# A change to a kernel

A Trainium2 kernel in Tile. Each change is traced through the code before it is run; then its result is given, and at the end why.

## The reference

~~~python
import numpy as np
def setup_inputs():
    B, S, D = 8, 8192, 512
    return {
        "x": np.random.randn(B, S, D).astype(np.float32),
        "lengths": np.random.randint(16, S, size=(B,)).astype(np.int64),
        "w": np.random.randn(D, D).astype(np.float32),
    }
def reference(x, lengths, w):
    B, S, D = x.shape
    pos = np.arange(S)[None, :, None]
    mask = (pos < lengths[:, None, None]).astype(np.float32)
    masked = x * mask
    cs = np.cumsum(masked, axis=1)
    midpoints = (lengths // 2).clip(0)
    b_idx = np.arange(B)
    mid_features = cs[b_idx, midpoints, :]
    return np.matmul(mid_features[:, None, :], w).squeeze(1).astype(np.float32)
import numpy as _np_drawn
_drawn = setup_inputs
def setup_inputs():
    _np_drawn.random.seed(118111574)
    return _drawn()
~~~

## The kernel

This version passes the check below.

~~~python
from contextlib import ExitStack, contextmanager
import concourse.bass as bass
import concourse.tile as tile
from concourse import mybir
from concourse._compat import with_exitstack
from concourse.ordered_engine_set import OrderedEngineSet
F32 = mybir.dt.float32
I32 = mybir.dt.int32
BF16 = mybir.dt.bfloat16
ALU = mybir.AluOpType
ds = bass.ds
P = 128
@with_exitstack
def kernel_body(
    ctx: ExitStack,
    tc: tile.TileContext,
    x: bass.AP,
    lengths: bass.AP,
    w: bass.AP,
    out: bass.AP,
):
    nc = tc.nc
    ctx.enter_context(nc.allow_non_contiguous_dma(reason="lengths"))
    B, S, D = x.shape
    G = 4
    BLK = P * G
    BLIND = 2
    NS = 3
    PER = 2 * NS
    ROUNDS = -(-(B * S // 2 // BLK - BLIND - 1) // PER)
    ITEMS = BLIND + ROUNDS * PER
    KC = D // P
    PARTS = [(256, 0, 2, 4), (128, 1, 4, 4), (64, 3, 4, 2)]
    CUTS = [0, 2, 3, 4]
    WT = G * B
    RR = -(-B // NS)
    xf = x.rearrange("b s d -> (b s) d")
    lens_words = lengths.tensor.reshape([B]).bitcast(I32).ap().rearrange("(o t) -> o t", o=1)
    ctx.enter_context(
        tc.tile_critical(sync_engine=mybir.EngineType.Pool, no_gpsimd_drain=True)
    )
    def sb(name, shape, dt=F32):
        return ctx.enter_context(nc.sbuf_tensor(name, shape, dt))
    def ps(name, shape):
        return ctx.enter_context(nc.psum_tensor(name, shape, F32))
    def sem(name):
        return tc.alloc_semaphore(name)
    first = sb("first", [P, BLIND, G, D])
    xt = sb("xt", [P, NS, 2, G, D])
    last = sb("last", [P, G, D])
    rem = sb("rem", [P, NS, G, D])
    wt = sb("wt", [P, KC, D])
    lens1 = sb("lens1", [1, 2 * NS * RR], I32)
    len_f = sb("len_f", [1, B])
    len_i = sb("len_i", [P, B], I32)
    ones = sb("ones", [1, P])
    zero = sb("zero", [1, P])
    idle = sb("idle", [P, P])
    tick = sb("tick", [P, 1], BF16)
    special = sb("special", [P, B])
    one8 = sb("one8", [P, B])
    cnt, blocks, has, usual, begin = [sb(n, [P, B + (n == "begin")], I32 if n in ("cnt", "blocks") else F32)
                                      for n in ("cnt", "blocks", "has", "usual", "begin")]
    K = S // 2 // BLK
    steps = sb("steps", [1, B, K], I32)
    above = sb("above", [1, B, K])
    usual1, begin1 = [sb(n + "1", [1, B + (n == "begin")]) for n in ("usual", "begin")]
    step_c = sb("step_c", [1, B - 1])
    step_a = sb("step_a", [1, B - 1])
    item = sb("item", [P, ITEMS], I32)
    item_a = sb("item_a", [1, ITEMS], I32)
    since = sb("since", [P, B + 1, ITEMS])
    part_a = sb("part_a", [1, ITEMS, B - 1])
    sum_a = sb("sum_a", [1, ITEMS])
    addr = sb("addr", [1, ITEMS], I32)
    row_last = sb("row_last", [1, 1], I32)
    cur_first = sb("cur_first", [P, BLIND, B])
    cur = sb("cur", [P, NS, 2, B])
    e_last = sb("e_last", [P, B])
    cap = sb("cap", [P, B, G], I32)
    pid = sb("pid", [P, 1], I32)
    m4 = sb("m4", [P, 1], I32)
    sh = sb("sh", [P, 1], I32)
    bits = sb("bits", [P, G], I32)
    thr_i = sb("thr_i", [P, 2], I32)
    thr = sb("thr", [P, G], I32)
    table = sb("table", [P, max(B * (WT + 1), NS * RR * WT)])
    cur_rem = sb("cur_rem", [P, NS, WT])
    fold_i = sb("fold_i", [P, B], I32)
    fold = sb("fold", [P, B])
    s_sb = sb("s_sb", [P, D])
    t_sb = sb("t_sb", [P, KC, 32])
    o_sb = [sb(f"o_sb{h}", [B, D // 2]) for h in range(2)]
    s_ps = ps("s_ps", [P, D])
    t_ps = ps("t_ps", [P, D])
    o_ps = ps("o_ps", [P, D])
    n_ps = ps("n_ps", [P, D])
    idle_ps = ps("idle_ps", [P, D])
    s_done, s_free, s_full = [[sem(f"{n}{k}") for k in range(NS)] for n in ("done", "free", "full")]
    s_rdone, s_rfree, s_rem = [[sem(f"{n}{q}") for q in range(NS)] for n in ("rdone", "rfree", "rem")]
    s_last = [sem(f"last{h}") for h in range(len(CUTS) - 1)]
    s_first = [sem(f"first{b}") for b in range(BLIND)]
    s_w, s_len1, s_out = sem("w"), sem("len1"), sem("out")
    s_pool, s_dve, s_pe, s_act = sem("pool"), sem("dve"), sem("pe"), sem("act")
    def take(eng, s, n):
        eng.wait_ge(s, n).then_inc(s, -n)
    def pairs(eng, n, body, k=0, most=NS):
        if k < most:
            with eng.If_cmp(n, 2 * k + 1, "IS_GE"):
                body(k)
                pairs(eng, n, body, k + 1, most)
    def rounds_of(eng, n, least):
        assert all((i + PER - 1) * 43 >> 8 == -(-i // PER) for i in range(ITEMS))
        to = eng.alloc_register(f"{eng.engine.name}_rounds")
        eng.reg_alu(to, n, PER - 1, ALU.add)
        eng.reg_alu(to, to, 43, ALU.mult)
        eng.reg_alu(to, to, 8, ALU.logical_shift_right)
        eng.reg_alu(to, to, least, ALU.max)
        return eng.snap(to, min_val=least, max_val=ROUNDS)
    def less(eng, n, by):
        eng.reg_alu(n, n, by, ALU.subtract)
        eng.reg_alu(n, n, 0, ALU.max)
    DVE_SEL, DVE_ADDR, DVE_N, DVE_FIRST, DVE_MASK, DVE_ALL = 2, 15, 6, 32, 49, 58
    DVE_LAST = DVE_ALL + 6
    PE_ALL, PE_SUM, PE_OUT = 2, 3, 4
    nc.sync.dma_start(out=lens1[:, :2 * B], in_=lens_words).then_inc(s_len1, 16)
    nc.scalar.dma_start(out=wt[:], in_=w.rearrange("(p kc) d -> p kc d", kc=KC)).then_inc(s_w, 16)
    for b in range(BLIND):
        nc.sync.dma_start(
            out=first[:, b], in_=xf[b * S:b * S + BLK].rearrange("(p g) d -> p g d", g=G)
        ).then_inc(s_first[b], 16)
    block = nc.Block(no_gpsimd_drain=True)
    block.__enter__()
    @contextmanager
    def ending(eng, name, hint):
        eng.br(name)
        with nc.body(name, valid_engines=OrderedEngineSet([eng.engine])):
            yield
            eng.br(f"{name}_end").branch_hint(hint)
        nc.switch_bb(f"{name}_end")
    def rows(eng, at, base, offset, count):
        eng.reg_alu(at, base, offset, ALU.add)
        return xf[ds(eng.snap(at), count)]
    @block.sync
    def _(sp):
        hint = sp.mark_branch_hint_location()
        off, left, apart = [sp.alloc_register(f"sp_{n}") for n in ("off", "left", "apart")]
        at = [sp.alloc_register(f"sp_at{i}") for i in range(2)]
        facts = [sp.alloc_register(f"sp_fact{i}") for i in range(2)]
        sp.reg_mov(off, BLIND + 2)
        def load(k):
            take(sp, s_free[k], 1)
            def block(h, n=1):
                to = xt[:, k].rearrange("p h g d -> p (h g) d")[:, h * G:(h + n) * G]
                sp.dma_start(
                    out=to, in_=xf[ds(sp.snap(at[h]), n * BLK)].rearrange("(p g) d -> p g d", g=n * G)
                ).then_inc(s_full[k], 16)
            sp.reg_alu(apart, at[1], at[0], ALU.subtract)
            with sp.If_cmp(left, 2 * k + 2, "IS_GE"):
                with sp.If_cmp(apart, BLK, "IS_EQ"):
                    block(0, 2)
                    sp.sem_inc(s_full[k], 16)
                with sp.Else():
                    block(0)
                    block(1)
            with sp.Else():
                block(0)
                sp.sem_inc(s_full[k], 16)
            if k == NS - 1:
                sp.wait_ge(s_dve, DVE_ALL)
            sp.load(at, addr[:, ds(sp.snap(off, min_val=BLIND + 2, max_val=ITEMS - 2), 2)])
            sp.reg_alu(off, off, 2, ALU.add)
            sp.reg_alu(off, off, ITEMS - 2, ALU.min)
        sp.wait_ge(s_dve, DVE_ADDR)
        sp.load([left] + at, addr[:, BLIND - 1:BLIND + 2])
        with sp.Fori(0, rounds_of(sp, left, 1)):
            pairs(sp, left, load)
            less(sp, left, PER)
        sp.wait_ge(s_dve, DVE_ALL)
        sp.load([facts[0]], addr[:, :1])
        sp.load([facts[1]], row_last[:])
        with sp.If_cmp(facts[0], 1, "IS_GE"):
            from_rows = xf[ds(sp.snap(facts[1]), BLK)].rearrange("(p g) d -> p g d", g=G)
            for h, (a, b) in enumerate(zip(CUTS, CUTS[1:])):
                sp.dma_start(out=last[:, a:b], in_=from_rows[:, a:b]).then_inc(s_last[h], 16)
        with ending(sp, "sp_last", hint):
            sp.wait_ge(s_dve, DVE_LAST)
            sp.dma_start(out=out[:, :D // 2], in_=o_sb[0][:]).then_inc(s_out, 16)
    @block.scalar
    def _(act):
        hint = act.mark_branch_hint_location()
        alu = act.reg_alu
        base, at, t = [act.alloc_register(f"act_{n}") for n in ("base", "at", "t")]
        words = [act.alloc_register(f"act_n{i}") for i in range(2 * NS)]
        pair, top = act.alloc_register("act_pair"), 2 * NS * (RR - 1)
        some = act.alloc_register("act_some")
        act.reg_mov(base, 0)
        act.reg_mov(pair, 0)
        act.reg_mov(some, B)
        act.memzero(lens1[:, 2 * B:])
        for q in range(NS):
            act.memzero(rem[:, q]).then_inc(s_rfree[q], 1)
        act.wait_ge(s_len1, 16)
        with act.Fori(0, RR):
            act.load(words, lens1[:, ds(act.snap(pair, min_val=0, max_val=top), 2 * NS)])
            def rest(q):
                n = words[2 * q]
                alu(t, n, 1, ALU.logical_shift_right)
                alu(t, t, 1, ALU.add)
                alu(n, t, n, ALU.min)
                take(act, s_rfree[q], 1)
                for count, start, step, g in PARTS:
                    alu(t, n, count, ALU.bitwise_and)
                    with act.If_cmp(t, 1, "IS_GE"):
                        alu(t, n, ~(2 * count - 1), ALU.bitwise_and)
                        act.dma_start(
                            out=rem[start::step, q, :g],
                            in_=rows(act, at, base, t, count).rearrange("(p g) d -> p g d", g=g),
                        ).then_inc(s_rem[q], 16)
                    with act.Else():
                        act.sem_inc(s_rem[q], 16)
                alu(at, n, ~63, ALU.bitwise_and)
                alu(at, at, base, ALU.add)
                alu(t, n, 63, ALU.bitwise_and)
                def load_last(count):
                    to = rem[3::4, q, 2:] if count > 32 else rem[3:4 * count:4, q, 2:3]
                    act.dma_start(
                        out=to,
                        in_=xf[ds(act.snap(at), count)].rearrange("(g p) d -> p g d", g=to.shape[1]),
                    ).then_inc(s_rem[q], 16)
                with act.If_cmp(t, 33, "IS_GE"):
                    load_last(64)
                with act.Else():
                    with act.If_cmp(t, 17, "IS_GE"):
                        load_last(32)
                    with act.Else():
                        with act.If_cmp(t, 1, "IS_GE"):
                            load_last(16)
                        with act.Else():
                            act.sem_inc(s_rem[q], 16)
                alu(base, base, S, ALU.add)
            for q in range(NS):
                if q < B - NS * (RR - 1):
                    rest(q)
                else:
                    with act.If_cmp(some, q + 1, "IS_GE"):
                        rest(q)
            less(act, some, NS)
            alu(pair, pair, 2 * NS, ALU.add)
            alu(pair, pair, top, ALU.min)
        with ending(act, "act_last", hint):
            act.wait_ge(s_pe, PE_OUT)
            for j in range(2):
                copy = act.copy(out=o_sb[1][:, j * P:(j + 1) * P], in_=o_ps[64 + 32 * j:64 + 32 * j + B, :P])
            copy.then_inc(s_act, 1)
            act.wait_ge(s_act, 1)
            act.dma_start(out=out[:, D // 2:], in_=o_sb[1][:]).then_inc(s_out, 16)
    @block.gpsimd
    def _(pool):
        for a, b, one in ((0, BLIND, 2), (BLIND, B - 1, 1), (B - 1, B, 2)):
            pool.iota(steps[:, a:b], pattern=[[0, b - a], [2 * BLK, K]], base=one * 2 * BLK - 2,
                      channel_multiplier=0)
        pool.iota(item[:], pattern=[[1, ITEMS]], base=0, channel_multiplier=0)
        pool.iota(item_a[:], pattern=[[BLK, ITEMS]], base=BLK - BLIND * BLK, channel_multiplier=0)
        pool.iota(pid[:], pattern=[[0, 1]], base=0, channel_multiplier=1)
        pool.iota(thr_i[:], pattern=[[P, 2]], base=0, channel_multiplier=1)
        pool.iota(fold_i[:], pattern=[[-1, B]], base=128, channel_multiplier=1).then_inc(s_pool, 1)
        for k in range(NS):
            pool.sem_inc(s_free[k], 1)
        pool.memset(tick[:], 1.0)
        pool.memset(idle[:], 1.0).then_inc(s_pool, 1)
    @block.vector
    def _(dve):
        done = 0
        hint = dve.mark_branch_hint_location()
        def step(do, *args, **kw):
            nonlocal done
            if done:
                dve.wait_ge(s_dve, done)
            do(*args, **kw).then_inc(s_dve, 1)
            done += 1
        def shape(ap, *to):
            return ap.to_broadcast(to)
        step(dve.memset, ones[:], 1.0)
        step(dve.memset, zero[:], 0.0)
        assert done == DVE_SEL
        step(dve.memset, one8[:], 1.0)
        step(dve.memset, step_c[:], float(S))
        step(dve.memset, step_c[:, BLIND - 1:BLIND], float(S - BLK))
        dve.wait_ge(s_len1, 16)
        step(dve.tensor_copy, out=len_f[:], in_=lens1[:, :2 * B:2])
        assert done == DVE_N, done
        def sinces(begin, a, b):
            parts = begin.shape[0]
            step(dve.tensor_tensor, out=since[:parts, 1:B, a:b],
                 in0=shape(item[:parts, a:b].unsqueeze(1), parts, B - 1, b - a),
                 in1=shape(begin[:, 1:B].unsqueeze(2), parts, B - 1, b - a), op=ALU.is_ge)
        def addresses(a, b):
            step(dve.tensor_tensor, out=part_a[:, a:b],
                 in0=since[:1, 1:B, a:b].rearrange("p b i -> p i b"),
                 in1=shape(step_a[:].unsqueeze(1), 1, b - a, B - 1), op=ALU.mult)
            step(dve.tensor_reduce, out=sum_a[:, a:b], in_=part_a[:, a:b], axis=mybir.AxisListType.X, op=ALU.add)
            step(dve.tensor_tensor, out=addr[:, a:b], in0=item_a[:, a:b], in1=sum_a[:, a:b], op=ALU.add)
        dve.wait_ge(s_pool, 1)
        step(dve.tensor_tensor, out=above[:], in0=shape(lens1[:, :2 * B:2].unsqueeze(2), 1, B, K), in1=steps[:],
             op=ALU.is_ge)
        step(dve.tensor_reduce, out=usual1[:], in_=above[:], axis=mybir.AxisListType.X, op=ALU.add)
        step(dve.tensor_tensor_scan, out=begin1[:, 1:], data0=one8[:1], data1=usual1[:],
             initial=float(BLIND), op0=ALU.mult, op1=ALU.add)
        step(dve.tensor_scalar, out=addr[:, 1:2], in0=begin1[:, B:], scalar1=float(-BLIND), scalar2=None, op0=ALU.add)
        step(dve.scalar_tensor_tensor, out=step_a[:], in0=usual1[:, :B - 1], scalar=float(-BLK), in1=step_c[:],
             op0=ALU.mult, op1=ALU.add)
        sinces(begin1, BLIND, BLIND + PER)
        addresses(BLIND, BLIND + PER)
        assert done == DVE_ADDR, done
        step(dve.memset, special[:], 0.0)
        step(dve.memset, special[:, :BLIND], 1.0)
        step(dve.memset, special[:, B - 1:], 1.0)
        step(dve.memset, since[:, :1], 1.0)
        step(dve.memset, since[:, B:], 0.0)
        step(dve.memset, cur_first[:], 0.0)
        step(dve.memset, bits[:], 256)
        step(dve.memset, thr[:], 0)
        step(dve.memset, table[:], 0.0)
        dve.wait_ge(s_pe, 1)
        step(dve.tensor_copy, out=len_i[:], in_=n_ps[:, :B])
        step(dve.tensor_scalar, out=cnt[:], in0=len_i[:], scalar1=1, scalar2=None, op0=ALU.logical_shift_right)
        step(dve.tensor_scalar, out=cnt[:], in0=cnt[:], scalar1=1, scalar2=None, op0=ALU.add)
        step(dve.tensor_tensor, out=cnt[:], in0=cnt[:], in1=len_i[:], op=ALU.min)
        step(dve.tensor_scalar, out=blocks[:], in0=cnt[:], scalar1=9, scalar2=None, op0=ALU.logical_shift_right)
        step(dve.scalar_tensor_tensor, out=has[:], in0=blocks[:], scalar=1.0, in1=special[:],
             op0=ALU.is_ge, op1=ALU.mult)
        step(dve.tensor_copy, out=cur_first[:].rearrange("p k b -> p (k b)")[:, ::B + 1], in_=has[:, :BLIND])
        step(dve.tensor_copy, out=addr[:, :1], in_=has[:1, B - 1:])
        assert done == DVE_FIRST, done
        step(dve.tensor_tensor, out=usual[:], in0=blocks[:], in1=has[:], op=ALU.subtract)
        step(dve.tensor_tensor_scan, out=begin[:, 1:], data0=one8[:], data1=usual[:],
             initial=float(BLIND), op0=ALU.mult, op1=ALU.add)
        sinces(begin, 0, ITEMS)
        step(dve.tensor_tensor, out=cur[:].rearrange("p k h b -> p b (k h)"), in0=since[:, :B, BLIND:BLIND + PER],
             in1=since[:, 1:, BLIND:BLIND + PER], op=ALU.subtract)
        step(dve.tensor_scalar, out=m4[:], in0=pid[:], scalar1=3, scalar2=None, op0=ALU.bitwise_and)
        step(dve.tensor_scalar, out=pid[:], in0=pid[:], scalar1=1, scalar2=None, op0=ALU.bitwise_and)
        step(dve.tensor_scalar, out=sh[:], in0=m4[:], scalar1=1, scalar2=None, op0=ALU.is_gt)
        step(dve.tensor_scalar, out=sh[:], in0=sh[:], scalar1=1, scalar2=None, op0=ALU.add)
        step(dve.tensor_tensor, out=sh[:], in0=sh[:], in1=pid[:], op=ALU.mult)
        step(dve.tensor_tensor, out=bits[:], in0=bits[:], in1=shape(sh[:], P, G),
             op=ALU.logical_shift_right)
        step(dve.tensor_scalar, out=m4[:], in0=m4[:], scalar1=3, scalar2=None, op0=ALU.is_equal)
        step(dve.tensor_tensor, out=bits[:, 2:], in0=bits[:, 2:], in1=shape(m4[:], P, 2),
             op=ALU.subtract)
        step(dve.tensor_scalar, out=thr_i[:], in0=thr_i[:], scalar1=2, scalar2=None,
             op0=ALU.logical_shift_right)
        step(dve.tensor_tensor, out=thr[:, 2:], in0=thr_i[:], in1=shape(m4[:], P, 2), op=ALU.mult)
        tab = table[:, :B * (WT + 1)].rearrange("p (b q) -> p b q", b=B)
        step(dve.tensor_tensor, out=cap[:], in0=shape(cnt[:].unsqueeze(2), P, B, G),
             in1=shape(bits[:].unsqueeze(1), P, B, G), op=ALU.bitwise_and)
        step(dve.tensor_tensor, out=tab[:, :, 0:G * B:B], in0=cap[:],
             in1=shape(thr[:].unsqueeze(1), P, B, G), op=ALU.is_gt)
        rests = table[:, :NS * RR * WT].rearrange("p (r q w) -> p r q w", q=NS, w=WT)
        step(dve.tensor_copy, out=cur_rem[:], in_=rests[:, 0])
        assert done == DVE_MASK, done
        addresses(BLIND + PER, ITEMS)
        step(dve.tensor_scalar, out=row_last[:], in0=blocks[:1, B - 1:], scalar1=BLK,
             scalar2=(B - 1) * S - BLK, op0=ALU.mult, op1=ALU.add)
        step(dve.memset, t_ps[:, :P], 0.0)
        step(dve.memset, e_last[:], 0.0)
        step(dve.memset, e_last[:, B - 1:], 1.0)
        step(dve.tensor_scalar, out=fold_i[:], in0=fold_i[:], scalar1=31, scalar2=None,
             op0=ALU.bitwise_and)
        step(dve.tensor_scalar, out=fold[:], in0=fold_i[:], scalar1=0, scalar2=None,
             op0=ALU.is_equal)
        assert done == DVE_ALL, done
        dve.wait_ge(s_dve, done)
        left, at, of, some = [dve.alloc_register(f"dve_{n}") for n in ("left", "at", "of", "some")]
        dve.load([left], addr[:, 1:2])
        dve.reg_mov(at, BLIND + PER)
        dve.reg_mov(of, 1)
        dve.reg_mov(some, B - NS)
        with dve.Fori(1, rounds_of(dve, left, RR)):
            less(dve, left, PER)
            def weights(k):
                take(dve, s_done[k], 1)
                here = ds(dve.snap(at, min_val=BLIND + PER, max_val=ITEMS - PER) + 2 * k, 2)
                dve.tensor_tensor(
                    out=cur[:, k], in0=since[:, :B, here].rearrange("p b h -> p h b"),
                    in1=since[:, 1:, here].rearrange("p b h -> p h b"), op=ALU.subtract,
                ).then_inc(s_free[k], 1)
            for k in range(NS):
                pairs(dve, left, weights, k, k + 1)
                with dve.If_cmp(some, k + 1, "IS_GE"):
                    take(dve, s_rdone[k], 1)
                    dve.tensor_copy(
                        out=cur_rem[:, k],
                        in_=rests[:, ds(dve.snap(of, min_val=1, max_val=RR - 1), 1), k].rearrange("p o w -> p (o w)"),
                    ).then_inc(s_rfree[k], 1)
            less(dve, some, NS)
            dve.reg_alu(at, at, PER, ALU.add)
            dve.reg_alu(at, at, ITEMS - PER, ALU.min)
            dve.reg_alu(of, of, 1, ALU.add)
            dve.reg_alu(of, of, RR - 1, ALU.min)
        dve.wait_ge(s_pe, PE_ALL)
        for h in range(2):
            step(dve.tensor_copy, out=s_sb[:, 2 * P * h:2 * P * (h + 1)], in_=s_ps[:, 2 * P * h:2 * P * (h + 1)])
        dve.wait_ge(s_pe, PE_SUM)
        for h in range(2):
            step(dve.transpose, out=t_sb[:, 2 * h:2 * h + 2].rearrange("p k c -> p (k c)"),
                 in_=t_ps[:, :P].rearrange("p (c k) -> p k c", k=KC)[:, 2 * h:2 * h + 2])
        with ending(dve, "dve_last", hint):
            dve.wait_ge(s_pe, PE_OUT)
            for j in range(2):
                step(dve.tensor_copy, out=o_sb[0][:, j * P:(j + 1) * P], in_=o_ps[32 * j:32 * j + B, :P])
        assert done == DVE_LAST, done
    @block.tensor
    def _(pe):
        def add(j, weights, rows):
            return pe.matmul(s_ps[32 * j:32 * j + B], lhsT=weights, rhs=rows,
                             start=False, stop=False, skip_group_check=True,
                             tile_position=(0, 32 * j))
        def add_column(j, weights, row):
            return pe.matmul(t_ps[32 * j:32 * j + B, :P], lhsT=weights, rhs=row[:, P * j:P * (j + 1)],
                             start=False, stop=False, skip_group_check=True,
                             tile_position=(0, 32 * j))
        def keep_busy(n=1):
            for _ in range(n):
                pe.matmul(idle_ps[:], lhsT=idle[:], rhs=idle[:, :1].to_broadcast((P, D)), start=True, stop=True)
        def tell():
            pe.matmul(idle_ps[:1, :1], lhsT=tick[:], rhs=tick[:], start=True,
                      stop=True).then_inc(s_pe, 1)
        pe.addr_align(256, offset=80, max_nops=0)
        hint = pe.mark_branch_hint_location()
        pe.wait_ge(s_dve, DVE_SEL)
        pe.matmul(s_ps[:], lhsT=zero[:], rhs=zero[:, :1].to_broadcast((1, D)), start=True,
                  stop=False, skip_group_check=True)
        pe.wait_ge(s_dve, DVE_N)
        pe.matmul(n_ps[:, :B], lhsT=ones[:], rhs=len_f[:], start=True, stop=True).then_inc(s_pe, 1)
        pe.wait_ge(s_pool, 2)
        keep_busy()
        left, some, has_last = [pe.alloc_register(f"pe_{n}") for n in ("left", "some", "has")]
        pe.wait_ge(s_dve, DVE_FIRST)
        pe.load([has_last, left], addr[:, :2])
        pe.reg_mov(some, B)
        rounds = rounds_of(pe, left, RR)
        for b in range(BLIND):
            keep_busy(b)
            pe.wait_ge(s_first[b], 16)
            for j in range(G):
                add(j, cur_first[:, b], first[:, b, j])
        BUSY = [3, 1, 0]
        pe.wait_ge(s_dve, DVE_MASK)
        with pe.Fori(0, rounds):
            def add_pair(k):
                keep_busy(BUSY[k])
                take(pe, s_full[k], 32)
                with pe.If_cmp(left, 2 * k + 2, "IS_GE"):
                    for j in range(G):
                        add(j, cur[:, k, 1], xt[:, k, 1, j])
                for j in range(G):
                    mm = add(j, cur[:, k, 0], xt[:, k, 0, j])
                mm.then_inc(s_done[k], 1)
            for k in range(NS):
                pairs(pe, left, add_pair, k, k + 1)
                with pe.If_cmp(some, k + 1, "IS_GE"):
                    take(pe, s_rem[k], 16 * (len(PARTS) + 1))
                    for j in range(G):
                        mm = add(j, cur_rem[:, k, j * B:(j + 1) * B], rem[:, k, j])
                    mm.then_inc(s_rdone[k], 1)
            less(pe, left, PER)
            less(pe, some, NS)
        tell()
        def add_last(h):
            pe.wait_ge(s_last[h], 16)
            for g in range(CUTS[h], CUTS[h + 1]):
                for j in range(4):
                    mm = add_column(j, e_last[:], last[:, g])
            return mm
        def fold_half(h):
            pe.wait_ge(s_dve, DVE_ALL + 1 + h)
            for j in range(2 * h, 2 * h + 2):
                mm = add_column(j, fold[:], s_sb)
            return mm
        with pe.If_cmp(has_last, 1, "IS_GE"):
            add_last(0)
            fold_half(0)
            add_last(1)
            fold_half(1)
            add_last(2).then_inc(s_pe, 1)
        with pe.Else():
            fold_half(0)
            fold_half(1).then_inc(s_pe, 1)
        with ending(pe, "product", hint):
            pe.wait_ge(s_w, 16)
            for kc in range(KC):
                if kc % 2 == 0:
                    pe.wait_ge(s_dve, DVE_ALL + 3 + kc // 2)
                for j in range(4):
                    mm = pe.matmul(o_ps[32 * j:32 * j + B, :P], lhsT=t_sb[:, kc, :B],
                                   rhs=wt[:, kc, j * P:(j + 1) * P],
                                   start=(kc == 0), stop=(kc == KC - 1), tile_position=(0, 32 * j))
            mm.then_inc(s_pe, 1)
    block.__exit__(None, None, None)
    nc.sync.wait_ge(s_out, 32)
_INS = ['x', 'lengths', 'w']
_OUTS = [((8, 512), 'float32')]
def kernel(**inputs):
    import numpy as _np
    import concourse.bacc as _bacc
    import concourse.tile as _tile
    from concourse import mybir as _mybir
    from concourse.bass_utils import run_bass_kernel_spmd as _run
    nc = _bacc.Bacc("TRN2", target_bir_lowering=False, num_devices=1)
    arrays, args = {}, []
    for name in _INS:
        a = _np.ascontiguousarray(inputs[name])
        if a.dtype.kind in "iu":
            a = a.astype(_np.int64)
        arrays[f"in_{name}_dram"] = a
        args.append(nc.dram_tensor(f"in_{name}_dram", a.shape, _mybir.dt.from_np(a.dtype), kind="ExternalInput").ap())
    for i, (shape, dtype) in enumerate(_OUTS):
        dt = _mybir.dt.from_np(_np.dtype(dtype))
        args.append(nc.dram_tensor(f"out_{i}_dram", shape, dt, kind="ExternalOutput").ap())
    with _tile.TileContext(nc) as tc:
        kernel_body(tc, *args)
    r = _run(nc, [arrays], core_ids=[0])
    got = tuple(r.results[0][f"out_{i}_dram"] for i in range(len(_OUTS)))
    return got[0]
~~~

## The check

Each version is built for the chip and then run in the instruction-level simulator with its race detector on. The run must end, and the outputs must be finite and agree with the reference within bounds. A version can fail by a data race, a semaphore race, a deadlock, NaN or inf, wrong values, a read of memory that it has not written, or a refusal by the build. The simulator fills memory that was never written with NaN and refuses most reads of bytes that still belong to an earlier tile. Tile gives a tile its slot at its first write; tiles of one tag take their slots in the order in which the code first writes them, while other ready work may be reordered; a deadlock over slots is found when the kernel is built. The race detector takes semaphore waits and drains, with what follows from them, as order. Queue order serves between TensorE's matmuls and transposes, except in the row-tile case below; on another engine it does not order a compute instruction's write after an earlier compute instruction's read, whatever the distance. It also counts as data races, when nothing orders them, two engines on one PSUM bank and 32-partition quadrant, reads included; two matmuls from different row tiles of one tiling mode into one bank and quadrant; and two Pool instructions in which different Q7 cores both read or both write the same 16 partitions, the cores being counted from each operand's start partition. A wait on an engine's compute instruction covers its earlier compute instructions. Most reads of SBUF or PSUM bytes last written under another tensor's name are refused, padding included.

## Change 1, to the kernel above

~~~diff
--- before.py
+++ after.py
@@ -31,7 +31,8 @@
     ITEMS = BLIND + ROUNDS * PER
     KC = D // P
     PARTS = [(256, 0, 2, 4), (128, 1, 4, 4), (64, 3, 4, 2)]
-    CUTS = [0, 2, 3, 4]
+    ENDS = [(slice(0, 2), slice(0, D)), (slice(2, 3), slice(0, D)),
+            (slice(3, 4), slice(0, D // 2)), (slice(3, 4), slice(D // 2, D))]
     WT = G * B
     RR = -(-B // NS)
     xf = x.rearrange("b s d -> (b s) d")
@@ -92,13 +93,13 @@
     t_sb = sb("t_sb", [P, KC, 32])
     o_sb = [sb(f"o_sb{h}", [B, D // 2]) for h in range(2)]
     s_ps = ps("s_ps", [P, D])
-    t_ps = ps("t_ps", [P, D])
+    t_ps = [ps(f"t_ps{h}", [P, D]) for h in range(2)]
     o_ps = ps("o_ps", [P, D])
     n_ps = ps("n_ps", [P, D])
     idle_ps = ps("idle_ps", [P, D])
     s_done, s_free, s_full = [[sem(f"{n}{k}") for k in range(NS)] for n in ("done", "free", "full")]
     s_rdone, s_rfree, s_rem = [[sem(f"{n}{q}") for q in range(NS)] for n in ("rdone", "rfree", "rem")]
-    s_last = [sem(f"last{h}") for h in range(len(CUTS) - 1)]
+    s_last = [sem(f"last{h}") for h in range(len(ENDS))]
     s_first = [sem(f"first{b}") for b in range(BLIND)]
     s_w, s_len1, s_out = sem("w"), sem("len1"), sem("out")
     s_pool, s_dve, s_pe, s_act = sem("pool"), sem("dve"), sem("pe"), sem("act")
@@ -120,11 +121,14 @@
     def less(eng, n, by):
         eng.reg_alu(n, n, by, ALU.subtract)
         eng.reg_alu(n, n, 0, ALU.max)
-    DVE_SEL, DVE_ADDR, DVE_N, DVE_FIRST, DVE_MASK, DVE_ALL = 2, 15, 6, 32, 49, 58
+    DVE_SEL, DVE_ADDR, DVE_N, DVE_FIRST, DVE_MASK, DVE_ALL = 2, 15, 6, 32, 49, 59
     DVE_LAST = DVE_ALL + 6
-    PE_ALL, PE_SUM, PE_OUT = 2, 3, 4
+    PE_ALL, PE_SUM, PE_OUT = 2, 3, 5
     nc.sync.dma_start(out=lens1[:, :2 * B], in_=lens_words).then_inc(s_len1, 16)
-    nc.scalar.dma_start(out=wt[:], in_=w.rearrange("(p kc) d -> p kc d", kc=KC)).then_inc(s_w, 16)
+    for h in range(2):
+        nc.scalar.dma_start(
+            out=wt[:, 2 * h:2 * h + 2], in_=w[D // 2 * h:D // 2 * (h + 1)].rearrange("(p k) d -> p k d", k=2)
+        ).then_inc(s_w, 16)
     for b in range(BLIND):
         nc.sync.dma_start(
             out=first[:, b], in_=xf[b * S:b * S + BLK].rearrange("(p g) d -> p g d", g=G)
@@ -181,8 +185,8 @@
         sp.load([facts[1]], row_last[:])
         with sp.If_cmp(facts[0], 1, "IS_GE"):
             from_rows = xf[ds(sp.snap(facts[1]), BLK)].rearrange("(p g) d -> p g d", g=G)
-            for h, (a, b) in enumerate(zip(CUTS, CUTS[1:])):
-                sp.dma_start(out=last[:, a:b], in_=from_rows[:, a:b]).then_inc(s_last[h], 16)
+            for h, (some, columns) in enumerate(ENDS):
+                sp.dma_start(out=last[:, some, columns], in_=from_rows[:, some, columns]).then_inc(s_last[h], 16)
         with ending(sp, "sp_last", hint):
             sp.wait_ge(s_dve, DVE_LAST)
             sp.dma_start(out=out[:, :D // 2], in_=o_sb[0][:]).then_inc(s_out, 16)
@@ -363,7 +367,8 @@
         addresses(BLIND + PER, ITEMS)
         step(dve.tensor_scalar, out=row_last[:], in0=blocks[:1, B - 1:], scalar1=BLK,
              scalar2=(B - 1) * S - BLK, op0=ALU.mult, op1=ALU.add)
-        step(dve.memset, t_ps[:, :P], 0.0)
+        for h in range(2):
+            step(dve.memset, t_ps[h][:, :P // 2], 0.0)
         step(dve.memset, e_last[:], 0.0)
         step(dve.memset, e_last[:, B - 1:], 1.0)
         step(dve.tensor_scalar, out=fold_i[:], in0=fold_i[:], scalar1=31, scalar2=None,
@@ -401,11 +406,11 @@
             dve.reg_alu(of, of, RR - 1, ALU.min)
         dve.wait_ge(s_pe, PE_ALL)
         for h in range(2):
-            step(dve.tensor_copy, out=s_sb[:, 2 * P * h:2 * P * (h + 1)], in_=s_ps[:, 2 * P * h:2 * P * (h + 1)])
-        dve.wait_ge(s_pe, PE_SUM)
+            step(dve.tensor_copy, out=s_sb[:, D // 2 * h:D // 2 * (h + 1)], in_=s_ps[:, D // 2 * h:D // 2 * (h + 1)])
         for h in range(2):
+            dve.wait_ge(s_pe, PE_SUM + h)
             step(dve.transpose, out=t_sb[:, 2 * h:2 * h + 2].rearrange("p k c -> p (k c)"),
-                 in_=t_ps[:, :P].rearrange("p (c k) -> p k c", k=KC)[:, 2 * h:2 * h + 2])
+                 in_=t_ps[h][:, :P // 2].rearrange("p (c k) -> p k c", k=2))
         with ending(dve, "dve_last", hint):
             dve.wait_ge(s_pe, PE_OUT)
             for j in range(2):
@@ -417,10 +422,12 @@
             return pe.matmul(s_ps[32 * j:32 * j + B], lhsT=weights, rhs=rows,
                              start=False, stop=False, skip_group_check=True,
                              tile_position=(0, 32 * j))
-        def add_column(j, weights, row):
-            return pe.matmul(t_ps[32 * j:32 * j + B, :P], lhsT=weights, rhs=row[:, P * j:P * (j + 1)],
-                             start=False, stop=False, skip_group_check=True,
-                             tile_position=(0, 32 * j))
+        def add_columns(h, weights, row):
+            for j in range(4):
+                at = D // 2 * h + P // 2 * j
+                mm = pe.matmul(t_ps[h][32 * j:32 * j + B, :P // 2], lhsT=weights, rhs=row[:, at:at + P // 2],
+                               start=False, stop=False, skip_group_check=True, tile_position=(0, 32 * j))
+            return mm
         def keep_busy(n=1):
             for _ in range(n):
                 pe.matmul(idle_ps[:], lhsT=idle[:], rhs=idle[:, :1].to_broadcast((P, D)), start=True, stop=True)
@@ -467,29 +474,23 @@
                     mm.then_inc(s_rdone[k], 1)
             less(pe, left, PER)
             less(pe, some, NS)
+        with pe.If_cmp(has_last, 1, "IS_GE"):
+            pe.wait_ge(s_last[0], 16)
+            for g in range(2):
+                add(g, e_last[:], last[:, g])
         tell()
-        def add_last(h):
-            pe.wait_ge(s_last[h], 16)
-            for g in range(CUTS[h], CUTS[h + 1]):
-                for j in range(4):
-                    mm = add_column(j, e_last[:], last[:, g])
-            return mm
-        def fold_half(h):
+        with pe.If_cmp(has_last, 1, "IS_GE"):
+            pe.wait_ge(s_last[1], 16)
+            for h in range(2):
+                add_columns(h, e_last[:], last[:, 2])
+        for h in range(2):
+            with pe.If_cmp(has_last, 1, "IS_GE"):
+                pe.wait_ge(s_last[2 + h], 16)
+                add_columns(h, e_last[:], last[:, 3])
             pe.wait_ge(s_dve, DVE_ALL + 1 + h)
-            for j in range(2 * h, 2 * h + 2):
-                mm = add_column(j, fold[:], s_sb)
-            return mm
-        with pe.If_cmp(has_last, 1, "IS_GE"):
-            add_last(0)
-            fold_half(0)
-            add_last(1)
-            fold_half(1)
-            add_last(2).then_inc(s_pe, 1)
-        with pe.Else():
-            fold_half(0)
-            fold_half(1).then_inc(s_pe, 1)
+            add_columns(h, fold[:], s_sb[:]).then_inc(s_pe, 1)
         with ending(pe, "product", hint):
-            pe.wait_ge(s_w, 16)
+            pe.wait_ge(s_w, 32)
             for kc in range(KC):
                 if kc % 2 == 0:
                     pe.wait_ge(s_dve, DVE_ALL + 3 + kc // 2)
~~~

### Trace

1. Hunks in order.
- `CUTS` becomes `ENDS`: four pieces of the last block, namely groups 0-1, group 2, and group 3 in two column halves.
- `t_ps` becomes a list of two PSUM tensors, and `s_last` has four semaphores.
- `DVE_ALL` 58→59, `PE_OUT` 4→5.
- `wt` is loaded by two DMAs, both on `s_w`, with a different row layout.
- SP issues the four `last` pieces.
- DVE: two `t_ps` memsets, `s_sb` copies respelled, one wait per transpose.
- PE: `add_column` becomes `add_columns`. Groups 0-1 of `last` go into `s_ps` before `tell()`. The tail becomes per half, and the product waits for `s_w` 32.

2. Pieces of `last`. `last[:, some, columns]` and `from_rows[:, some, columns]` have equal shapes: [128,2,512], [128,1,512], [128,1,256], [128,1,256]. Together they cover all four groups and all 512 columns. Each has its own semaphore, raised by 16 and waited at 16, which is the full count. The halves have 1 KiB runs in one dimension, well under any descriptor limit. Nothing writes `last` elsewhere.

3. PSUM space. The tensors are `s_ps`, `t_ps0`, `t_ps1`, `o_ps`, `n_ps`, `idle_ps`. Each is [128,512] fp32 = 2 KiB per partition, so six banks of eight. Does a 64-column use share a bank with another tensor? Each tensor is a whole bank, so no.

4. DVE counts. After `DVE_MASK` = 49: `addresses` gives 52, `row_last` 53, two `t_ps` memsets 55, two `e_last` memsets 57, `fold_i` 58, `fold` 59. The assertion holds. The copies reach 60 and 61, the transposes 62 and 63, and the `o_sb[0]` copies 65 = `DVE_LAST`. PE waits `DVE_ALL + 1 + h` = 60, 61 for `s_sb`, and `DVE_ALL + 3 + kc // 2` = 62, 63 for `t_sb`. Each names the producing step.

5. PE counts. The `n_ps` matmul makes `s_pe` 1, `tell()` 2, `add_columns(0, fold…)` 3, `add_columns(1, fold…)` 4, and the product 5. DVE waits 2, then `PE_SUM + h` = 3 and 4, then 5. ACT waits 5. Only PE increments `s_pe` and nothing lowers it, so each value is reached by one instruction. The value does not depend on `has_last`, since both fold increments are outside the `If_cmp`.

6. Weights. The new layout puts `w[256h+2p+k]` at `wt[p, 2h+k]`. Does the transposed sum agree? `add_columns` puts features 256h+64j+c' in `t_ps[h][32j+b, c']`. The view `"p (c k) -> p k c"` with k=2 over 64 columns has c = 32, so block k takes c' = 2c+k. After the 32×32 block transpose, `t_sb[32j+c, 2h+k, b]` holds feature 256h+64j+2c+k = 256h+2(32j+c)+k. With p = 32j+c this is the same row. Example: h=1, j=2, c=5, k=1 gives 256+128+11 = 395, and p=69 gives 256+138+1 = 395.

7. `s_w`. Two DMAs raise it by 16 each. Could 32 be met with data outstanding? The Trainium skill's page on DMA warns about intermediate values of a shared semaphore; 32 is the sum of all increments, so both have landed. The wait `pe.wait_ge(s_w, 32)` uses only that total.

8. Groups 0-1 into `s_ps`. `add(g, e_last[:], last[:, g])` writes rows 32g to 32g+7 and all 512 columns, with `start=False`. The zero matmul at the start set `s_ps` to zero with its bits set, and the loop's adds kept it so; this adds. `e_last` is one only in column B-1 = 7, so sample 7's row in quadrants 0 and 1 gains the two groups. Fold weight `(p - b) & 31 == 0` sums rows 7, 39, 71, 103, so those groups are counted once. Groups 2 and 3 reach `t_ps` in both halves once each. Total: four groups, 512 rows.

9. Who orders `e_last` for PE now that its first read is before `tell()`? It comes after `pe.wait_ge(s_last[0], 16)`, and SP issues that DMA only after `sp.wait_ge(s_dve, DVE_ALL)`. So steps up to 59, `e_last` and both `t_ps` memsets included, precede it. Without a last block, the first use of `t_ps` and `fold` follows the wait for 60.

10. Can the new wait before `tell()` lock? DVE waits for `PE_ALL`; PE waits for `s_last[0]`; SP needs its rounds done and `s_dve` 59. SP's rounds need `s_free`, from DVE's loop, which needs `s_done` from PE's loop. First trip: Pool supplies the free slots. A middle trip: PE finishes a pair, DVE refills weights, SP loads. Last trip: no refill is owed. None of that needs `tell()`, so SP reaches the `last` DMAs. Both engines test the same `addr[0]`, written at step 32, so SP issues exactly when PE waits.

11. `s_ps` read against write. DVE's copies follow `s_pe` 2. The tick matmul comes after the two new groups, and the Trainium skill's TensorE page states that matmuls complete in program order, so the adds are finished. After `tell()` no instruction writes `s_ps`.

12. Bank conflicts in the tail. DVE's first transpose can run while PE adds half 1. It reads `t_ps0`; PE's remaining writes go to `t_ps[1]`, then `o_ps`. Transpose 1 waits for 4, after the last write to `t_ps1`. `s_sb` copy 1 reads `s_ps` while PE writes `t_ps0`: separate banks. All `add_columns` have K = 128 and tile positions (0, 32j), one row tile.

13. Accumulation bits. No `start=True` touches `t_ps0` or `t_ps1`. Rows written by the first matmul hold memset zeros, so overwriting and adding agree; the next adds. Rows 8-31 of each quadrant stay zero from `t_ps[h][:, :P // 2]`, exactly the 64 columns the transpose reads, so no NaN enters.

14. Operands. `row[:, at:at + P // 2]` tops out at 256+192+64 = 512. For h=0 it reads columns 0-255, covered by `s_last[2]` and step 60; for h=1, 256-511, covered by `s_last[3]` and step 61. The transpose shapes, [128,2,32] in and [128,64] out, match in size and are fp32. `s_sb[:]` is a plain access pattern.

15. Weighing: layout, counts, banks and orders all close. The riskiest new access is the first transpose of `t_ps0` while PE still works on the second half; separate banks and `dve.wait_ge(s_pe, PE_SUM + h)` close it. Next is `e_last` before `tell()`, closed by SP's wait on `DVE_ALL`. The forecast is that the version will pass.

Verdict before the run: it passes the check (chance of passing: 94 in 100).

### Result

The version passed the check.

## Why change 1 passed

A near version failed with a data race:

~~~text
PsumBankConflict: PSUM bank conflict (core 0): DVE READ(s_ps) and the earlier Activation READ(s_ps) both use PSUM bank 0, partitions 0-31, and nothing orders them: the earlier instruction is Activation instruction #20 and engine DVE is only synchronized with Activation instructions through #6.
Prior Instruction I-420 : ACT TensorCopy wait:S[pe]>=2 out=[dt.float32@s_sb_set+256:[[512, 128], [1, 256]]] in=[dt.float32@s_ps_set+256:[[512, 128], [1, 256]]]  update:S[act]++1
Current Instruction I-640 : DVE TensorCopy wait:S[dve]>=58 out=[dt.float32@s_sb_set:[[512, 128], [1, 256]]] in=[dt.float32@s_ps_set:[[512, 128], [1, 256]]]  update:S[dve]++1
~~~

From that version to this one (the hunks that bear on the fault; 4 others are left out):

~~~diff
--- before.py
+++ after.py
@@ -94,5 +94,5 @@
     o_sb = [sb(f"o_sb{h}", [B, D // 2]) for h in range(2)]
     s_ps = ps("s_ps", [P, D])
-    t_ps = ps("t_ps", [P, D])
+    t_ps = [ps(f"t_ps{h}", [P, D]) for h in range(2)]
     o_ps = ps("o_ps", [P, D])
     n_ps = ps("n_ps", [P, D])
@@ -253,6 +253,4 @@
             alu(pair, pair, 2 * NS, ALU.add)
             alu(pair, pair, top, ALU.min)
-        act.wait_ge(s_pe, PE_ALL)
-        act.copy(out=s_sb[:, D // 2:], in_=s_ps[:, D // 2:]).then_inc(s_act, 1)
         with ending(act, "act_last", hint):
             act.wait_ge(s_pe, PE_OUT)
@@ -407,9 +406,10 @@
             dve.reg_alu(of, of, RR - 1, ALU.min)
         dve.wait_ge(s_pe, PE_ALL)
-        step(dve.tensor_copy, out=s_sb[:, :D // 2], in_=s_ps[:, :D // 2])
+        for h in range(2):
+            step(dve.tensor_copy, out=s_sb[:, D // 2 * h:D // 2 * (h + 1)], in_=s_ps[:, D // 2 * h:D // 2 * (h + 1)])
         for h in range(2):
             dve.wait_ge(s_pe, PE_SUM + h)
             step(dve.transpose, out=t_sb[:, 2 * h:2 * h + 2].rearrange("p k c -> p (k c)"),
-                 in_=t_ps[:, P // 2 * h:P // 2 * (h + 1)].rearrange("p (c k) -> p k c", k=2))
+                 in_=t_ps[h][:, :P // 2].rearrange("p (c k) -> p k c", k=2))
         with ending(dve, "dve_last", hint):
             dve.wait_ge(s_pe, PE_OUT)
@@ -476,26 +475,24 @@
             less(pe, left, PER)
             less(pe, some, NS)
-        tell()
         with pe.If_cmp(has_last, 1, "IS_GE"):
             pe.wait_ge(s_last[0], 16)
             for g in range(2):
-                add_columns(e_last[:], last[:, g])
-        pe.wait_ge(s_dve, DVE_ALL + 1)
-        pe.wait_ge(s_act, 1)
-        add_columns(fold[:], s_sb[:])
+                add(g, e_last[:], last[:, g])
+        tell()
         with pe.If_cmp(has_last, 1, "IS_GE"):
             pe.wait_ge(s_last[1], 16)
-            add_columns(e_last[:], last[:, 2])
             for h in range(2):
+                add_columns(h, e_last[:], last[:, 2])
+        for h in range(2):
+            with pe.If_cmp(has_last, 1, "IS_GE"):
                 pe.wait_ge(s_last[2 + h], 16)
-                add_columns(e_last[:], last[:, 3, ENDS[2 + h][1]], slice(h, h + 1)).then_inc(s_pe, 1)
-        with pe.Else():
-            for h in range(2):
-                tell()
+                add_columns(h, e_last[:], last[:, 3])
+            pe.wait_ge(s_dve, DVE_ALL + 1 + h)
+            add_columns(h, fold[:], s_sb[:]).then_inc(s_pe, 1)
         with ending(pe, "product", hint):
             pe.wait_ge(s_w, 32)
             for kc in range(KC):
                 if kc % 2 == 0:
-                    pe.wait_ge(s_dve, DVE_ALL + 2 + kc // 2)
+                    pe.wait_ge(s_dve, DVE_ALL + 3 + kc // 2)
                 for j in range(4):
                     mm = pe.matmul(o_ps[32 * j:32 * j + B, :P], lhsT=t_sb[:, kc, :B],
~~~

The easiest break is two engines in one PSUM bank during the tail. After `dve.wait_ge(s_pe, PE_ALL)`, both column halves of `s_ps` are copied out by DVE, one `step` after the other, and ACT never reads `s_ps`.

The near version gave the second half to ACT: `act.copy(out=s_sb[:, D // 2:], in_=s_ps[:, D // 2:])`. Both engines waited only for `s_pe` 2, so nothing ordered the two reads. The message names them: I-420 on ACT from column 256, I-640 on DVE from column 0, both in bank 0, partitions 0-31. The deciding rule is in the check and the message: one bank and quadrant counts, reads included, though the columns are disjoint. The Trainium skill's PSUM page measures the same pairing as an error on trn2.

The near version also kept both halves in one `t_ps`. With a last block, DVE's first transpose could start at `s_pe` 3 while PE still wrote the other half into that bank. The run stopped earlier, so that is likely but not run. Here `t_ps = [ps(f"t_ps{h}", [P, D]) for h in range(2)]` separates the banks, and `dve.wait_ge(s_pe, PE_SUM + h)` guards each.

The groups added to `s_ps` precede `tell()`. The PSUM and TensorE pages state that matmuls complete in program order, so `s_pe` 2 covers them.

The trace in hindsight. The forecast was right. Step 12 decided it with separate banks for the two transposes, together with step 11 for `s_ps` writes against reads. Recounted: `s_dve` 59, then 60 and 61 for the copies, 62 and 63 for the transposes, 65 at the end; `s_pe` 2, 3, 4, 5; feature 395 = 256 + 138 + 1; six banks.

Step 11 looks only at writers of `s_ps`. It does not say that DVE is its sole reader, the point the near run shows to matter; the printed ACT code bears it out. The pass settles, in the simulator, the doubts on locking, on `e_last` before `tell()` and on the new weight layout. No step rested on left-out lines.

To carry over. When a change splits the evacuation of a PSUM tensor or pipelines its halves between engines, check every pair of engines on each bank and 32-partition quadrant, two readers of disjoint columns included.
